# A change to a kernel

A Trainium2 kernel in Tile for eight cores. Each change is traced through the code before it is run; then its result is given, and at the end why.

## The inputs

From the reference program:

~~~python
D_MODEL = 1024
BATCH = 1
SEQ = 512
DEPTH = 2
GRID_W = 64
CTX_LEN = 256
N_EVEN = (DEPTH + 1) // 2
N_ODD = DEPTH // 2
S5_WIDTH = D_MODEL // 2
S5_H = 16
S5_GROUPS = S5_WIDTH // S5_H
S5_P = 64
CONV_WIDTH = D_MODEL - S5_WIDTH
CONV_K = 31
IN_EVEN = S5_WIDTH + 2 * CONV_WIDTH
POOL_WINDOWS = (2, 4, 8, 16)
POOL_GROUPS = len(POOL_WINDOWS)
POOL_CH = D_MODEL // POOL_GROUPS
D_FF = 4 * D_MODEL
N_MOD = 6
EPS = 1e-6
DT_MIN = 1e-3
DT_MAX = 1e-1
LAMBDA_RE_MAX = -1e-4
kernel_name = 'hybrid_s5_conformer_pool_dit'
~~~

The reference program's inputs, by name, type and shape, before any split over the cores:

~~~text
x: bfloat16 [1, 512, 1024]
c: bfloat16 [1, 1024]
ctx: bfloat16 [1, 256, 1024]
c_ctx: bfloat16 [1024]
w_ada: bfloat16 [2, 1024, 6144]
b_ada: bfloat16 [2, 6144]
norm_mix_g: bfloat16 [2, 1024]
norm_mlp_g: bfloat16 [2, 1024]
w_in: bfloat16 [1, 1024, 1536]
w_out: bfloat16 [1, 1024, 1024]
s5_lam_re: bfloat16 [1, 2, 32, 64]
s5_lam_im: bfloat16 [1, 2, 32, 64]
s5_log_step: bfloat16 [1, 2, 32]
s5_b_re: bfloat16 [1, 2, 32, 64, 16]
s5_b_im: bfloat16 [1, 2, 32, 64, 16]
s5_c_re: bfloat16 [1, 2, 32, 16, 64]
s5_c_im: bfloat16 [1, 2, 32, 16, 64]
s5_d: bfloat16 [1, 512]
s5_w_glu: bfloat16 [1, 512, 512]
conv_w: bfloat16 [1, 31, 512]
conv_b: bfloat16 [1, 512]
conv_ln_g: bfloat16 [1, 512]
conv_ln_b: bfloat16 [1, 512]
pool_w: bfloat16 [1, 4, 256, 256]
pool_b: bfloat16 [1, 4, 256]
pool_scale: bfloat16 [1, 1024]
mlp_w1: bfloat16 [2, 1024, 4096]
mlp_w2: bfloat16 [2, 4096, 1024]
final_g: bfloat16 [1024]
~~~

## The kernel

This version passes the check below. Parts that the changes do not touch are left out, as marked.

~~~python
import math
import ml_dtypes
import numpy as np
import concourse.bass as bass
from concourse import mybir
A = mybir.AluOpType
F = mybir.ActivationFunctionType
AX = mybir.AxisListType
BF = mybir.dt.bfloat16
F32 = mybir.dt.float32
ALL = [list(range(8))]
CORES = ("core_a", "core_b", "hbm")
PI = math.pi
MAGIC = 12582912.0
RSQ_C = 1.8352577676715825e-20
I32 = mybir.dt.int32
TURN = 6.2831845
EPS = 1e-6
def input_shard_spec():
    return {
        "ctx": (None, CORES, None),
        "c": (None, CORES),
# ... lines 23 to 37 left out
def _tables():
# ... lines 39 to 41 left out
    def emb(pos):
        ang = pos.astype(np.float32)[:, None] * omega[None, :]
        return np.concatenate([np.sin(ang), np.cos(ang)], axis=-1)
# ... lines 45 to 47 left out
    selb = np.zeros((128, 8, 4, 64), np.float32)
# ... lines 49 to 52 left out
    id2 = np.tile(np.eye(64, dtype=np.float32), (2, 1))
# ... lines 54 to 64 left out
    idx = np.tile(kvn.ravel()[None], (128, 1))
# ... lines 66 to 79 left out
    for r in range(8):
        edge[r, :8] = pos[(64 * r - 8 + np.arange(8)) % 512]
        edge[r, 8:] = pos[(64 * r + 64 + np.arange(8)) % 512]
        for gi, win in enumerate((2, 4, 8, 16)):
            left = win // 2
            right = win - 1 - left
            for t in range(64):
# ... lines 87 to 89 left out
                for s in range(lo, hi + 1):
                    pmat[r, s - (64 * r - 8), gi, t] += 1.0 / (hi - lo + 1)
                pmat[r, t + 8, gi, t] -= 1.0
    return (
        eye,
        selm.reshape(128, -1).astype(bf),
        big,
        selb.reshape(128, -1).astype(bf),
        pos.astype(bf),
        edge.astype(bf),
        pmat.reshape(8, 80, 256).astype(bf),
    )
def kernel(tc, ins, outs):
    nc = tc.nc
    V, S, G, T = nc.vector, nc.scalar, nc.gpsimd, nc.tensor
# ... lines 105 to 107 left out
    big_d = nc.inline_tensor(big_np, name="tab_big")
    selb_d = nc.inline_tensor(selb_np, name="tab_selb")
    pos_d = nc.inline_tensor(pos_np, name="tab_pos")
    edge_d = nc.inline_tensor(edge_np, name="tab_edge")
    pmat_d = nc.inline_tensor(pmat_np, name="tab_pmat")
    pid = nc.partition_id()
    with (
        tc.sbuf_pool(name="sb", bufs=1) as sb,
        tc.psum_pool(name="ps", bufs=8) as pp,
    ):
        n_alloc = [0]
        scope = [None]
        def ps(shape, dt=F32):
            return pp.tile(shape, dt, tag="ps", name="ps")
        def new(shape, dt=F32, name="t", pool=None):
            n_alloc[0] += 1
            return (pool or scope[0] or sb).tile(shape, dt, name=f"{name}_{n_alloc[0]}")
        def tt(eng, out, a, b, op):
            return eng.tensor_tensor(out=out, in0=a, in1=b, op=op)
        def stt(out, a, s, b, op0, op1):
            return V.scalar_tensor_tensor(out=out, in0=a, scalar=s, in1=b, op0=op0, op1=op1)
        def ts(eng, out, a, s1, s2, op0, op1=None):
            if op1 is None:
                return eng.tensor_scalar(out=out, in0=a, scalar1=s1, scalar2=None, op0=op0)
            return eng.tensor_scalar(out=out, in0=a, scalar1=s1, scalar2=s2, op0=op0, op1=op1)
        def act(out, in_, func, **kw):
            return S.activation(out=out, in_=in_, func=func, **kw)
        link = [None, None]
        def chained(inst):
            if link[0] is not None:
                after(inst, link[0])
            link[1] = inst
            return inst
        def chain():
            link[0] = link[1]
        def free():
            link[0] = None
        def mm(out, lhsT, rhs, start=True, stop=True):
            return chained(T.matmul(out, lhsT=lhsT, rhs=rhs, start=start, stop=stop))
        def flip(out, in_, identity):
            return chained(T.transpose(out, in_, identity))
        def bc(ap, axis, n):
            ap = ap.unsqueeze(axis)
            shape = list(ap.shape)
            shape[axis] = n
            return ap.to_broadcast(shape)
        def after(inst, dep):
            tc.add_manual_dep(
                inst if isinstance(inst, mybir.Instruction) else inst.ins,
                (dep if isinstance(dep, mybir.Instruction) else dep.ins).name,
                mybir.DependencyInfo(mybir.DependencyClass.Sync, mybir.DependencyReason.DATA),
            )
        def order(dep, inst):
            after(inst, dep)
            return inst
        minus_half = sb.tile([128, 1], F32, name="minus_half")
        V.memset(minus_half[:], -0.5)
        def rsq1(out, mean_sq):
            n = out.shape[0]
            ts(V, out, mean_sq, EPS, None, A.add)
            return tt(G, out, out, minus_half[0:n], A.pow)
        def rsq(y, mean_sq, x, t):
            ts(V, x, mean_sq, EPS, None, A.add)
            ts(V, y.bitcast(I32), x.bitcast(I32), 1, 0x7FFFFFFF, A.logical_shift_right, A.bitwise_xor)
            ts(V, y, y, RSQ_C, None, A.mult)
            for _ in range(2):
                tt(V, t, y, y, A.mult)
                stt(t, t, -0.5, x, A.mult, A.mult)
                done = stt(y, t, 1.5, y, A.add, A.mult)
            return done
        sq, aq = nc.sync, nc.scalar
        early = tc.sbuf_pool(name="early", bufs=1)
        scope[0] = early.__enter__()
        warm = new([128, 1], F32, "warm", sb)
        V.memset(warm[:], 0.0)
# ... lines 183 to 185 left out
        behind = [None]
        def load(q, out, in_, small=False):
            inst = q.dma_start(out=out, in_=in_)
            last_load[:] = [inst]
            if behind[0] is not None:
                after(inst, behind[0])
                if small:
                    return
                if len(paced) >= 2:
                    after(inst, paced[-2])
                paced.append(inst)
        def loads_behind(trigger):
            behind[0] = trigger
# ... lines 199 to 206 left out
        pos = new([64, 1024], BF, "pos")
        hx = new([16, 1024], BF, "hx")
        ex = new([16, 1024], BF, "ex")
        rba = new([128, 128], BF, "rba", sb)
        V.memset(rba[96:128, :], 0.0)
        rbb = new([128, 128], BF, "rbb", sb)
        V.memset(rbb[:], 0.0)
        lst = new([128, 2], BF, "lst")
        eye = new([128, 192], BF, "eye", sb)
        big = new([128, big_np.shape[1]], BF, "big", sb)
        pmt_ = new([80, 256], BF, "pmt", sb)
        bt = new([128, 2, 4, 16], BF, "bt")
        ctl = new([128, 2, 2, 64], BF, "ctl")
        win = new([128, 8, 1536], BF, "win")
        dsk = new([32, 2], BF, "dsk")
        selm = new([128, 2, 192], BF, "selm")
        selb = new([128, 8, 256], BF, "selb")
        wglu = new([64, 8, 512], BF, "wglu", sb)
        wout = new([128, 8, 1024], BF, "wout", sb)
# ... lines 226 to 235 left out
        load(pq_, rcw[15:16, 0:64], cw[1920:1984].unsqueeze(0))
        load(sq, tk[0:64], ins["x"][0][bass.ds(pid * 64, 64)])
        load(sq, pos[:], pos_d[bass.ds(pid * 64, 64)])
        load(sq, hb[64:96, :], ins["ctx"][0])
        load(sq, big[:], big_d[:])
# ... lines 241 to 259 left out
        for h_ in range(2, 6):
            load(sq, win[:, :, 256 * h_ : 256 * h_ + 256], wv[:, :, 256 * h_ : 256 * h_ + 256])
        def load_ada(l, c0):
            load(sq, wada[:, l, c0 : c0 + 2048], ins["w_ada"][l][:, c0 : c0 + 2048])
        def load_out(i):
            r0_, half = 4 * (i // 2), i % 2
            b0 = 512 * half + 64 * r0_
            load(
                sq,
                wout[64 * half : 64 * half + 64, r0_ : r0_ + 4],
                ins["w_out"][0][b0 : b0 + 256].rearrange("(r p) c -> p r c", p=64),
            )
        w1v = [ins["mlp_w1"][l].rearrange("(k p) f -> p k f", p=128) for l in range(2)]
        w2v = [ins["mlp_w2"][l].rearrange("(k p) f -> p k f", p=128) for l in range(2)]
        def load_mlp(v, l, w, n):
            for h_ in range(2):
                load(sq, w[l][:, n * h_ : n * h_ + n], v[l][:, n * h_ : n * h_ + n])
# ... lines 277 to 305 left out
        cat = new([128, 8, 80], BF, "cat", sb)
        a2r = [new([128, 8, n], F32, f"a2r{i}", sb) for i, n in enumerate((32, 48))]
        open_ = [None, 0, None]
        def exchange(*shared):
            if open_[0] is not None:
                open_[2].__exit__(None, None, None)
            if shared:
                open_[2] = tc.collective(replica_groups=ALL, shared_outs=list(shared), sems=len(shared))
                open_[0], open_[1] = open_[2].__enter__(), 0
        def send(dst, src, **pattern):
            col, n = open_[0], open_[1]
            open_[1] += 1
            inc = col.remote_dma_broadcast_einops(dst, src, remote_sem=col.sems[n], **pattern)
            col.wait_inc(col.sems[n], inc, acquire=[dst])
            return col.triggers[-1]
        SPREAD = "R p S f -> S p R f"
        GATHER = "R p f -> S p R f"
        hi, lo = slice(64, 128), slice(0, 64)
# ... lines 324 to 351 left out
        def taps(p, a):
            return tt(
                G,
                cdiag[:, a : a + 8, p],
                bc(id2, 1, 8),
                bc(cwh[:, p, a : a + 8], 2, 64),
                A.mult,
            )
# ... lines 360 to 431 left out
        for h_ in range(2):
            p_ = ps([128, 4, 96])
            pn.append(p_)
            for k in range(4):
                c0 = 512 * h_ + 128 * k
                mm(p_[:, k], hb[:, c0 : c0 + 128], dr[:])
        mod1 = new([128, 16, 2], F32, "mod1")
        mod_in = V.tensor_reduce(
            out=mod1[:].rearrange("p m e -> p (m e)"),
            in_=a1r[:].rearrange("p r f -> p f r"),
            axis=AX.X,
            op=A.add,
        )
# ... lines 445 to 447 left out
        for i in range(4):
            for k in (i, 4 + i):
                for e, (a_, b_) in enumerate(((0, 64), (64, 96))):
                    src = pn[k // 4][:, k % 4, a_:b_]
                    g_, b1_ = gsc[:, k, e : e + 1], mod1[:, k, e : e + 1]
                    if k < 4:
                        nm_done = ts(V, nm[:, k, a_:b_], src, g_, b1_, A.mult, A.add)
                    else:
                        nm_act = act(nm[:, k, a_:b_], src, F.Identity, scale=g_, bias=b1_)
        order(nm_done, ts(V, fk[:], fa[:], MAGIC, MAGIC, A.add, A.subtract))
        fa_done = order(taps_done, tt(G, fa[:], fa[:], fk[:], A.subtract))
        pt = ps([128, 2, 128], BF)
# ... lines 460 to 468 left out
        for k_ in range(8):
            k = 4 * (k_ % 2) + k_ // 2
            for m in range(4):
                u_ = mm(pu[m][:], win[:, k, 128 * m : 128 * m + 128], nm[:, k, :], start=(k_ == 0), stop=(k_ == 7))
                if m == 0 and k_ == 0:
                    after(u_, ct_done)
        us = new([64, 8, 96], BF, "us")
        for m in range(4):
            for e in range(2):
                dst, src = us[:, 2 * m + e, :], pu[m][64 * e : 64 * e + 64]
                if m < 2:
                    us_act = S.copy(dst, src)
                else:
                    us_done = V.tensor_copy(dst, src)
        loads_behind(us_done)
        send(ur[:], us[:], rearrange=SPREAD)
        load(sq, selb[:].rearrange("p t c -> p (t c)"), selb_d[:])
        order(taps_done, G.tensor_copy(selu[:, :, 112:128], id2[0:64].rearrange("p (g h) -> p g h", g=4)))
        sn = new([128, 4, 96], F32, "sn")
        cn = new([128, 4, 96], F32, "cn")
        order(us_act, act(fk[:], fa[:], F.Abs))
        order(us_act, act(sn[:], fa[:], F.Sin, scale=TURN))
        order(us_act, act(cn[:], fk[:], F.Sin, scale=-TURN, bias=hpi[:]))
        gel = new([128, 4], F32, "gel")
        gel_done = act(gel[:], cn[:, :, 95], F.Gelu_apprx_tanh)
        order(dr_done, tt(V, sh2[:], sh_[:], sh_[:], A.mult))
        lre_k = new([128, 4, 18], F32, "lrek")
        lim_k = new([128, 4, 18], F32, "limk")
        nlim_k = new([128, 4, 18], F32, "nlimk")
        order(nm_done, tt(V, lre_k[:], c1[:], mag[:], A.mult))
        order(nm_done, tt(V, lim_k[:], s1[:], mag[:], A.mult))
        ts(V, nlim_k[:], lim_k[:], -1.0, None, A.mult)
        cos1, ni = c1[:, :, 17], lim_k[:, :, 17]
        order(nm_done, tt(V, nr[:], em1[:], cos1, A.mult))
# ... lines 503 to 518 left out
        for gl in range(2):
            r_ = slice(64 * gl, 64 * gl + 64)
            V.tensor_copy(bbh[r_, :, :, gl, :], bb[r_])
        order(taps_done, tt(G, kd[:, :, 7, :], bc(eye16[:], 1, 2), bc(dsk[:], 2, 16), A.mult))
        cb = new([128, 1], F32, "cb", sb)
# ... lines 524 to 528 left out
        def replicate():
            return V.tensor_copy(bbq[:], bc(bbh[:].rearrange("p i j g h -> p (i j) (g h)"), 2, 4))
        def outer(eng, out, l, m, n, w):
            return tt(eng, out, bc(l, 3, w), bc(m, 2, n), A.mult)
        def first(dep, *args):
            after(outer(*args), dep)
        e_ = [new([128, 4, 8, 16], BF, f"e{i}") for i in range(4)]
        first(nm_done, V, e_[0][:], lre_k[:, :, 9:17], bb[:, 0], 8, 16)
        first(nm_done, V, e_[1][:], nlim_k[:, :, 9:17], bb[:, 1], 8, 16)
        first(nm_done, V, e_[3][:], lim_k[:, :, 9:17], bb[:, 0], 8, 16)
        gt = new([128, 2, 4, 9, 16], BF, "gt")
        g0 = new([128, 4, 9, 16], F32, "g0")
        g1 = new([128, 4, 9, 16], F32, "g1")
        g2 = new([128, 4, 9, 16], F32, "g2")
        g3 = new([128, 4, 9, 16], F32, "g3")
        outer(G, g0[:], lre_k[:, :, 0:9], ct[:, 0], 9, 16)
        outer(G, g1[:], lim_k[:, :, 0:9], ct[:, 1], 9, 16)
        order(us_done, tt(G, gt[:, 0], g0[:], g1[:], A.subtract))
        outer(G, g2[:], nlim_k[:, :, 0:9], ct[:, 0], 9, 16)
        chain()
        pv = ps([128, 4, 64])
        pg = ps([128, 4, 64])
        def gated(p_, o):
            for m in range(4):
                for k in range(8):
                    mm(
                        p_[:, m, :],
                        win[:, k, o + 128 * m : o + 128 * m + 128],
                        nm[:, k, 0:64],
                        start=(k == 0),
                        stop=(k == 7),
                    )
# ... lines 561 to 563 left out
        thg = new([128, 4, 64], BF, "thg")
        order(gel_done, act(thg[:], pg[:], F.Tanh, scale=0.5))
        vs = new([64, 8, 64], BF, "vs")
        vsv = vs[:].rearrange("p (m e) t -> p m e t", e=2)
        for e in range(2):
            r_ = slice(64 * e, 64 * e + 64)
            v_done = stt(vsv[:, :, e, :], thg[r_], 1.0, pv[r_], A.add, A.mult)
        first(v_done, V, e_[2][:], lre_k[:, :, 9:17], bb[:, 1], 8, 16)
        v_sent = send(vr[:], vs[:], rearrange=SPREAD)
        loads_behind(v_done)
        for c0 in (2048, 4096):
            load_ada(0, c0)
        load(sq, rbb[56:64, 64:128], ins["conv_ln_g"][0].rearrange("(m p) -> m p", p=64), True)
        load(sq, rbb[64:72, 64:128], ins["conv_ln_b"][0].rearrange("(m p) -> m p", p=64), True)
        load(sq, rbb[16:32, :], ins["norm_mlp_g"][:].rearrange("l (m p) -> (l m) p", p=128), True)
        load(sq, rbb[32:40, :], ins["pool_scale"][0].rearrange("(m p) -> m p", p=128), True)
        load(sq, rbb[40:48, :], ins["pool_b"][0].rearrange("m (a p) -> (m a) p", p=128), True)
        load(sq, rbb[48:56, :], ins["final_g"][:].rearrange("(m p) -> m p", p=128), True)
        load(sq, hx[0:8, :], ins["x"][0][bass.ds(((pid + 7) & 7) * 64 + 56, 8)], True)
        load(sq, hx[8:16, :], ins["x"][0][bass.ds(((pid + 1) & 7) * 64, 8)], True)
        load(sq, ex[:], edge_d[bass.ds(pid, 1)].rearrange("o p f -> (o p) f"), True)
        load(sq, pmt_[:], pmat_d[bass.ds(pid, 1)].rearrange("o p f -> (o p) f"), True)
        load(sq, wglu[:], ins["s5_w_glu"][0].rearrange("(r p) c -> p r c", p=64))
        for i in range(2):
            load_out(i)
        order(v_done, replicate())
        order(v_sent, outer(G, g3[:], lre_k[:, :, 0:9], ct[:, 1], 9, 16))
        gt_done = order(v_sent, tt(G, gt[:, 1], g2[:], g3[:], A.subtract))
        chain()
        uu = new([128, 4, 128], BF, "uu")
        pu4 = ps([128, 4, 8, 12])
        urv = ur[:].rearrange("p r (c t) -> p t r c", t=8)
        for g in range(4):
            for t in range(8):
                o = 16 * (7 - t)
                mm(pu4[:, g], selu[0:64, g, o : o + 128], urv[:, t], start=(t == 0), stop=(t == 7))
        S.copy(uu[:, :, 32:96].rearrange("p g (r c) -> p g r c", c=8), pu4[:, :, :, 0:8])
# ... lines 601 to 612 left out
        for i in range(2):
            for d in range(2):
                cols = slice(0, 96) if d == 0 else slice(32, 128)
                for q in range(2):
                    j = 2 * d + q
# ... lines 618 to 623 left out
        chain()
        hi, lo = slice(64, 128), slice(0, 64)
        chain()
        vrf = vr[:].rearrange("p r (t e) -> p e (r t)", e=2)
# ... lines 628 to 630 left out
        yv_padded = []
        def pads(r_):
            G.tensor_copy(yv[r_, 1:8, 0:8], yv[r_, 0:7, 64:72])
            yv_padded.append(G.tensor_copy(yv[r_, 0:7, 72:80], yv[r_, 1:8, 8:16]))
            return yv_padded[-1]
        def conv():
            pcv = ps([128, 256])
            for k2 in range(16):
# ... lines 639 to 644 left out
                )
            yvt = yv[hi, :, 8:72].rearrange("p s (t e) -> p e s t", e=2)
            for e in range(2):
                r_ = slice(64 * e, 64 * e + 64)
                act(yvt[:, e], pcv[r_].rearrange("p (s t) -> p s t", s=8), F.Identity, bias=cb[r_])
            pads_done = pads(hi)
            order(pads_done, tt(G, hx[:], hx[:], ex[:], A.add))
        cat2 = new([128, 8, 80], BF, "cat2", sb)
        def to_tokens(r_):
            send(cat[r_], yv[r_], rearrange=SPREAD)
            loads_behind(yv_padded[-1])
        kk = new([128, 2, 12, 16], BF, "kk")
        pk = ps([128, 2, 15, 16])
        mm(pk[:], eye32[:].rearrange("p c h -> p (c h)"), kd[:], stop=False)
        for d in range(2):
            o = 0 if d == 0 else 7
            off = 1 if d == 0 else 0
            for q in range(2):
                for i in range(2):
                    mm(
                        pk[:, q, o : o + 8, :],
                        bbq[:, 4 * i + 2 * d + q].rearrange("p c h -> p (c h)"),
                        gt[:, i, 2 * d + q, off : off + 8, :],
                        start=False,
                        stop=(d == 1 and q == 1 and i == 1),
                    )
        for c in range(4):
            r_ = slice(32 * c, 32 * c + 32)
            order(et_done, S.copy(kk[r_], pk[r_, :, c : c + 12, :]))
        chain()
        conv()
        to_tokens(hi)
        xr, xi = pst[0], pst[1]
        cosr, sinr = cn[:], sn[:]
        r0 = fa
        r1 = fk
        r2 = new([128, 4, 96], F32, "r2")
        r3 = new([128, 4, 96], F32, "r3")
        w_ = new([128, 2, 4, 96], F32, "wst")
        tt(V, r0[:], xr[:], cosr, A.mult)
        tt(V, r1[:], xi[:], sinr, A.mult)
        order(gt_done, tt(G, w_[:, 0], r0[:], r1[:], A.add))
        tt(V, r3[:], xr[:], sinr, A.mult)
        tt(V, r2[:], xi[:], cosr, A.mult)
        wst_done = tt(V, w_[:, 1], r2[:], r3[:], A.subtract)
        z_ = new([128, 2, 4, 96], F32, "zst")
        for d in range(2):
            for i in range(2):
                d0 = decay[:, 2 * d : 2 * d + 2].rearrange("p q n -> p (q n)")
                d1 = w_[:, i, 2 * d : 2 * d + 2].rearrange("p q n -> p (q n)")
                o_ = z_[:, i, 2 * d : 2 * d + 2].rearrange("p q n -> p (q n)")
                if d == 1:
                    d0, d1, o_ = d0[:, ::-1], d1[:, ::-1], o_[:, ::-1]
                V.tensor_tensor_scan(out=o_, data0=d0, data1=d1, initial=0.0, op0=A.mult, op1=A.add)
        st = new([128, 2, 4, 64], BF, "st")
        for d in range(2):
            js = slice(2 * d, 2 * d + 2)
            cs_ = slice(31, 95) if d == 0 else slice(1, 65)
            eng = V if d else G
            for i in range(2):
                a, b = (cosr, sinr) if i == 0 else (sinr, cosr)
                ta = r0[:, js, 0:64] if i == 0 else r2[:, js, 0:64]
                tb = r1[:, js, 0:64] if i == 0 else r3[:, js, 0:64]
                tt(eng, ta, z_[:, 0, js, cs_], a[:, js, cs_], A.mult)
                tt(eng, tb, z_[:, 1, js, cs_], b[:, js, cs_], A.mult)
                st_done = tt(eng, st[:, i, js, :], ta, tb, A.subtract if i == 0 else A.add)
        chain()
        mt = new([128, 4, 128], BF, "mt")
        pmt = ps([128, 2, 2, 128])
        for gl in range(2):
            for a in range(2):
                mm(
                    pmt[:, :, gl, :],
                    selm[:, gl, 64 - 64 * a : 192 - 64 * a],
                    kk[:, :, 4 * a : 4 * a + 8, :],
                    start=(a == 0),
# ... lines 721 to 726 left out
        def ada2(l):
            n = 48 if l else 32
            p_ = ps([128, n])
            for m in range(n):
                c0 = 128 * m + (0 if l else 2048)
                mm(p_[:, m : m + 1], wada[:, l, c0 : c0 + 128], cs[:, 0:1])
            a2_copied[:] = [S.copy(a2s[l][:], p_[:])]
        def send2(l):
            sent = send(a2r[l][:], a2s[l][:], repeat=GATHER)
            if l:
                loads_behind(sent)
        chain()
        vecs = new([128, 128], F32, "vecs", sb)
        pt = ps([128, 128], BF)
        flip(pt[:], rbb[:], ident)
        S.copy(vecs[:], pt[:])
        gmlp = [vecs[:, 16 + 8 * i : 24 + 8 * i] for i in range(2)]
        pscale, pbias, fing = vecs[:, 32:40], vecs[:, 40:48], vecs[:, 48:56]
        lng, lnb = vecs[64:128, 56:64], vecs[64:128, 64:72]
        lnh = new([128, 16], F32, "lnh", sb)
        ts(V, lnh[hi, 0:8], lng, 0.5, None, A.mult)
        ts(V, lnh[hi, 8:16], lnb, 0.5, None, A.mult)
        chain()
        ada2(0)
        send2(0)
        for i in range(2, 4):
            load_out(i)
        ya = new([128, 4, 64], BF, "ya")
        for gl in range(2):
            py = ps([128, 2, 64])
            r_ = slice(64 * gl, 64 * gl + 64)
            for q in range(2):
                g = 2 * q + gl
                mm(py[:, q], mt[:, g, :], uu[:, g, 32:96], start=True, stop=False)
                for d in range(2):
                    off = 0 if d == 0 else 1
                    for i in range(2):
                        mm(
                            py[:, q],
                            gt[r_, i, 2 * d + q, off : off + 8, :].rearrange("p t h -> p (t h)"),
                            st[r_, i, 2 * d + q, :],
                            start=False,
                            stop=(d == 1 and i == 1),
                        )
            act(ya[:].rearrange("p (q g) c -> p q g c", q=2)[:, :, gl, :], py[:], F.Gelu_apprx_tanh)
        chain()
        pm = ps([128, 80])
        for r in range(8):
            mm(pm[hi, :], mean_m[hi, 0:64], cat[hi, r, :], start=(r == 0), stop=(r == 7))
        xc = new([128, 8, 80], F32, "xc", sb)
        tt(V, xc[hi], cat[hi], bc(pm[hi, :], 1, 8), A.subtract)
        xsq = new([128, 8, 80], BF, "xsq", sb)
        tt(V, xsq[hi], xc[hi], xc[hi], A.mult)
        chain()
        chain()
        pyb = ps([64, 8, 64])
        for t in range(8):
            tr = 7 - t
            for g in range(4):
                mm(pyb[:, t, :], selb[:, tr, 64 * g : 64 * g + 64], ya[:, g, :], start=(g == 0), stop=(g == 3))
        pm2 = ps([128, 80])
        for r in range(8):
            mm(pm2[hi, :], mean_m[hi, 0:64], xsq[hi, r, :], start=(r == 0), stop=(r == 7))
        chain()
        for half in range(2):
            src = pyb[:].rearrange("p t (s c) -> p s c t", s=8)[:, 4 * half : 4 * half + 4]
            dst = yv[lo, 4 * half : 4 * half + 4, 8:72].rearrange("p s (c t) -> p s c t", t=8)
            S.copy(dst, src)
        pads(lo)
        to_tokens(lo)
        load_mlp(w1v, 0, w1, 4)
        for c0 in (0, 2048, 4096):
            load_ada(1, c0)
        chain()
        hT = new([128, 8, 80], F32, "hT", sb)
        pht = []
        for k2 in range(2):
            ph = ps([128, 4, 80])
            for k in range(4):
                c0 = 128 * (4 * k2 + k)
                mm(ph[:, k, :], hb[:, c0 : c0 + 128], halo, stop=False)
                mm(ph[:, k, :], hx[:, c0 : c0 + 128], halo2, start=False)
            pht.append(ph)
        chain()
        mods = [new([128, n], F32, "mod", sb) for n in (32, 48)]
        def reduce(l):
            V.tensor_reduce(out=mods[l][:], in_=a2r[l][:].rearrange("p r f -> p f r"), axis=AX.X, op=A.add)
            tt(V, mods[l][:], mods[l][:], bada[:, 16:48] if l == 0 else bada[:, 48:96], A.add)
        gate1 = [mods[0][:, 0:8], mods[1][:, 16:24]]
        gate2 = [mods[0][:, 24:32], mods[1][:, 40:48]]
        shm = [mods[0][:, 8:16], mods[1][:, 24:32]]
        scm = [mods[0][:, 16:24], mods[1][:, 32:40]]
        sc1l1 = mods[1][:, 8:16]
        gs, b1 = [], []
        for l in range(2):
            gs.append(new([128, 8], F32, "gs", sb))
            b1.append((new([128, 8], BF, "shm", sb), new([128, 4], F32, "b1", sb)))
        gsp = new([128, 8], F32, "gsp", sb)
        gps = new([128, 8], F32, "gps", sb)
        gpb = new([128, 8], F32, "gpb", sb)
        gpg = new([128, 8], F32, "gpg", sb)
        def vectors(l):
            reduce(l)
            stt(gs[l][:], scm[l], 1.0, gmlp[l], A.add, A.mult)
            return V.tensor_copy(b1[l][0][:], shm[l])
        vectors(0)
        rstd = new([128, 80], F32, "rstd", sb)
        rt_ = [new([128, 80], F32, "rt", sb) for _ in range(2)]
        rsq(rstd[hi], pm2[hi, :], rt_[0][hi], rt_[1][hi])
        xl = new([128, 8, 80], BF, "xl", sb)
        tl = new([128, 8, 80], BF, "tl", sb)
        for h_ in range(2):
            rs_ = slice(4 * h_, 4 * h_ + 4)
            tt(V, xc[hi, rs_], xc[hi, rs_], bc(rstd[hi, :], 1, 4), A.mult)
        for r in range(8):
            g_, b_ = lnh[hi, r : r + 1], lnh[hi, 8 + r : 9 + r]
            if r < 4:
                ts(V, xl[hi, r, :], xc[hi, r, :], g_, b_, A.mult, A.add)
            else:
                act(xl[hi, r, :], xc[hi, r, :], F.Identity, scale=g_, bias=b_)
        early.__exit__(None, None, None)
        late = tc.sbuf_pool(name="late", bufs=1, reuse_waits="tile")
        scope[0] = late.__enter__()
        def bias1(l):
            sb16, bl = b1[l]
            pb1 = ps([128, 4])
            for f in range(4):
                for k in range(8):
                    mm(pb1[:, f : f + 1], w1[l][:, k, 128 * f : 128 * f + 128], sb16[:, k : k + 1], start=(k == 0), stop=(k == 7))
            (S.copy if l else V.tensor_copy)(bl[:], pb1[:])
        pgl = ps([128, 4, 80])
        for m in range(4):
            for r in range(8):
                mm(pgl[:, m, :], wglu[:, r, 128 * m : 128 * m + 128], cat[lo, r, :], start=(r == 0), stop=(r == 7))
        yh = new([64, 8, 80], BF, "yh")
        ts(V, yh[:], cat[lo], 0.5, None, A.mult)
        tg = new([64, 8, 80], BF, "tg")
        tgv = tg[:].rearrange("p (m e) t -> p m e t", e=2)
        hiq = [slice(0, 4), slice(4, 8)]
        tl0 = act(tl[hi, hiq[0]], xl[hi, hiq[0]], F.Tanh)
        for e in range(2):
            tg_done = order(tl0, act(tgv[:, :, e, :], pgl[64 * e : 64 * e + 64], F.Tanh, scale=0.5))
        tl1 = order(tg_done, act(tl[hi, hiq[1]], xl[hi, hiq[1]], F.Tanh))
        for k2 in range(2):
            order(tl1, S.copy(hT[:, 4 * k2 : 4 * k2 + 4], pht[k2][:]))
        c0 = stt(cat2[hi, hiq[0]], tl[hi, hiq[0]], 1.0, xl[hi, hiq[0]], A.add, A.mult)
        c1 = order(c0, stt(cat2[lo], tg[:], 1.0, yh[:], A.add, A.mult))
        order(c1, stt(cat2[hi, hiq[1]], tl[hi, hiq[1]], 1.0, xl[hi, hiq[1]], A.add, A.mult))
        root0 = new([64, 2], F32, "root0")
        act(root0[:, 0:1], tg[:, 7, 79:80], F.Sqrt, scale=0.0)
        outs_ = [(0, 2), (2, 4), (4, 6), (6, 7), (7, 8)]
        cuts = [(0, 2), (2, 4), (4, 6), (6, 8)]
        def received(p, n, width):
            return (
                scope[0]
                .tile([128, 640 * n], BF, name=f"prcv{p}")[:, 0 : 8 * n * width]
                .rearrange("p (r f) -> p r f", r=8)
            )
        rcv0 = [received(p, b - a, 80) for p, (a, b) in enumerate(outs_)]
        gathered = [
            (
                [scope[0].tile([128, 8, b - a, 64], BF, name=f"na{l}{a}") for a, b in cuts],
# ... lines 889 to 893 left out
        exchange(
            *(t_[:] for t_ in (*gathered[0][0], gathered[0][1], a2r[1])),
            *rcv0,
            *(t_[:] for t_ in (*gathered[1][0], gathered[1][1])),
        )
        h1 = new([128, 8, 80], F32, "h1")
        hg1 = new([128, 8, 64], BF, "hg1")
        sq1 = new([128, 8, 64], BF, "sq1")
        p_st = ps([128, 64])
        def stat1(k):
            mm(p_st[:], inv[:], sq1[:, k, :], start=(k == 0), stop=(k == 7))
        for k in range(8):
            po = ps([128, 80])
# ... lines 907 to 909 left out
            if k % 2:
                ts(V, hg1[:, k, :], h1[:, k, 8:72], gs[0][:, k : k + 1], None, A.mult)
            else:
                act(hg1[:, k, :], h1[:, k, 8:72], F.Copy, scale=gs[0][:, k : k + 1])
            act(sq1[:, k, :], h1[:, k, 8:72], F.Square)
            if k >= 3:
# ... lines 916 to 920 left out
        free()
        def root(p_):
            r_ = new([128, 64], F32, "rms")
            act(r_[:], p_[:], F.Sqrt, bias=epsb[:])
            V.reciprocal(r_[:], r_[:])
            return r_
        def mlp(l, hg, root_, width, pad, done, mid=None):
            bl = b1[l][1]
            def part(fs, a, b):
                for f in fs:
                    chain()
                    for k in range(a, b):
                        m_ = mm(
                            ph_[f][:],
                            w1[l][:, k, 128 * f : 128 * f + 128],
                            na[where[k][0]][:, :, where[k][1], :],
                            start=(k == 0),
                            stop=(k == 7),
                        )
# ... lines 940 to 942 left out
                    na[p][:].rearrange("p r k t -> p r (k t)"),
                    hg[:, a:b].rearrange("p k t -> p (k t)"),
                    repeat=GATHER,
                )
            ph_ = [ps([128, 512]) for _ in range(4)]
            hid = scope[0].tile([128, 4, 512], BF, name="hid")
            raf = ra[:].rearrange("p r t -> p (r t)")
            where = {k: (p, k - a) for p, (a, b) in enumerate(cuts) for k in range(a, b)}
            part(range(4), 0, 2)
            sent = send(ra[:], root_()[:], repeat=GATHER)
            if mid:
                loads_behind(sent)
                load_mlp(w2v, 0, w2, 2)
            for f in range(4):
                part((f,), 2, 8)
                if f == 0 and mid:
                    chain()
                    v_last = mid()
                rs = scope[0].tile([128, 512], F32, name="rs", bufs=2)
                rs_ = tt(V, rs[:], ph_[f][:], raf, A.mult)
                if mid and f == 1:
                    after(rs_, v_last)
                rl = scope[0].tile([128, 512], BF, name="rl", bufs=2)
                act(rl[:], rs[:], F.Relu, bias=bl[:, f : f + 1])
                hid_done = tt(V, hid[:, f], rl[:], rl[:], A.mult)
            if mid:
                for k in range(8):
                    order(hid_done, ts(V, poolw[:, k], poolw[:, k], gsp[:, k : k + 1], None, A.mult))
            free()
            src, rcv = [], []
            for p, (a, b) in enumerate(outs_):
                n = b - a
                src.append(
                    scope[0]
                    .tile([128, 640 * n], BF, name=f"psrc{p}")[:, 0 : 8 * n * width]
                    .rearrange("p (r k t) -> p r k t", r=8, k=n)
                )
                rcv.append(received(p, n, width) if l else rcv0[p])
            if l:
                exchange(*rcv, og[0][:], og[1][:])
            def add_up(p):
                a, b = outs_[p]
                pq = ps([128, b - a, width])
                for r in range(8):
                    mm(pq[:].rearrange("p k t -> p (k t)"), ident, rcv[p][:, r], start=(r == 0), stop=(r == 7))
                for k in range(a, b):
                    done(k, pq[:, k - a, :])
# ... lines 990 to 993 left out
            for p, (a, b) in enumerate(outs_):
# ... lines 995 to 997 left out
                for k in range(a, b):
                    e = k - a
                    if k < 4:
                        po = early_[k]
                    else:
                        po = ps([128, 512])
                        for f in range(4):
# ... lines 1005 to 1007 left out
                    if pad or k % 2 == 1:
                        S.copy(dst, pov)
                    else:
                        V.tensor_copy(dst, pov)
                    if pad:
# ... lines 1013 to 1015 left out
                if p >= 3:
                    add_up(p - 3)
            if mid:
                bias1(1)
            for p in range(2, len(outs_)):
                add_up(p)
        h1b = new([128, 8, 64], F32, "h1b")
        h1g = new([128, 8, 64], F32, "h1g")
        g2g = new([128, 8], F32, "g2g")
        def prepare():
            ada2(1)
            send2(1)
            load(sq, poolw[:], ins["pool_w"][0].rearrange("g (a p) c -> p (g a) c", p=128))
            load_mlp(w1v, 1, w1, 4)
            load_mlp(w2v, 1, w2, 2)
            vectors(1)
            stt(gsp[:], sc1l1, 1.0, gmix[1], A.add, A.mult)
            tt(V, gps[:], gate1[1], pscale, A.mult)
            tt(V, gpb[:], gps[:], pbias, A.mult)
            vdone = tt(V, gpg[:], gps[:], gs[1][:], A.mult)
            order(vdone, tt(V, h1b[:], h1[:, :, 8:72], bc(gpb[:], 2, 64), A.add))
            tt(V, g2g[:], gate2[0], gs[1][:], A.mult)
            tt(G, h1g[:], h1b[:], bc(gs[1][:], 2, 64), A.mult)
            return vdone
        h2h = new([128, 8, 80], BF, "h2h")
        h2b = new([128, 8, 64], F32, "h2b")
        h2g = new([128, 8, 64], F32, "h2g")
        sq2 = new([128, 8, 80], BF, "sq2")
        rest = []
        second_last = []
        def second(k, sum_):
            second_last[:] = [stt(h2h[:, k, :], sum_, gate2[0][:, k : k + 1], h1[:, k, :], A.mult, A.add)]
            act(sq2[:, k, :], h2h[:, k, :], F.Square)
            rest.append((k, sum_))
            if k < 4:
                scaled(k, sum_)
        def scaled(k, sum_):
            stt(h2g[:, k, :], sum_[:, 8:72], g2g[:, k : k + 1], h1g[:, k, :], A.mult, A.add)
        mlp(0, hg1, lambda: root(p_st), 80, 8, second, prepare)
        p_s2 = ps([80, 1])
        ppl = [ps([80, 2, 256]) for _ in range(2)]
        for k in range(8):
            mm(ppl[k // 4][:, (k // 2) % 2], h2h[:, k, :], poolw[:, k, :], start=(k % 2 == 0), stop=(k % 2 == 1))
            mm(p_s2[:], sq2[:, k, :], inv[:, 0:1], start=(k == 0), stop=(k == 7))
        rp = new([80, 1], F32, "rp")
        rsq1(rp[:], p_s2[:])
        for k, sum_ in rest[4:]:
            scaled(k, sum_)
        qs = new([80, 4, 256], BF, "qs")
        S.mul(qs[:, 0:2], ppl[0][:], rp[:])
        ts(V, qs[:, 2:4], ppl[1][:], rp[:], None, A.mult)
        h3 = new([128, 8, 64], F32, "h3")
        h3g = new([128, 8, 64], BF, "h3g")
# ... lines 1069 to 1080 left out
        for k in range(8):
            order(h3_done, ts(G, dgf[:, k], ident, fing[:, k : k + 1], None, A.mult))
        sqf = new([128, 8, 64], BF, "sqf")
        def last(k, sum_):
            stt(h4[:, k, :], sum_, gate2[1][:, k : k + 1], h3[:, k, :], A.mult, A.add)
            act(sqf[:, k, :], h4[:, k, :], F.Square)
        def stat3():
            for k, sum_ in rest:
                order(h3_done, stt(h2b[:, k, :], sum_[:, 8:72], gate2[0][:, k : k + 1], h1b[:, k, :], A.mult, A.add))
            for k, pq in adds:
                order(h3_done, stt(h3[:, k], pq, gps[:, k : k + 1], h2b[:, k], A.mult, A.add))
                act(sq3[:, k], h3[:, k], F.Square)
                mm(p_s3[:], inv[:], sq3[:, k, :], start=(k == 0), stop=(k == 7))
            return root(p_s3)
        mlp(1, h3g, stat3, 64, 0, last)
        pfr = ps([64, 1])
        for k in range(8):
# ... lines 1098 to 1101 left out
        for p in range(2):
# ... lines 1103 to 1105 left out
            if p == 0:
                S.mul(os_[p][:], po[:].rearrange("p k c -> p (k c)"), rf[:])
            else:
                ts(V, os_[p][:], po[:].rearrange("p k c -> p (k c)"), rf[:], None, A.mult)
            send(og[p][:], os_[p][:], repeat=GATHER)
        exchange()
        for p in range(2):
            (sq if p == 0 else aq).dma_start(
                out=outs[0][0][:, 512 * p : 512 * p + 512].rearrange("(r p) c -> p r c", p=64), in_=og[p][:]
            )
        late.__exit__(None, None, None)
~~~

## The check

Each version is built for the chip and then run in the instruction-level simulator with its race detector on. The run must end, and the outputs must be finite and agree with the reference within bounds. A version can fail by a data race, a semaphore race, a deadlock, NaN or inf, wrong values, a read of memory that it has not written, or a refusal by the build. The simulator fills memory that was never written with NaN and refuses most reads of bytes that still belong to an earlier tile. Tile gives a tile its slot at its first write; tiles of one tag take their slots in the order in which the code first writes them, while other ready work may be reordered; a deadlock over slots is found when the kernel is built. The race detector takes semaphore waits and drains, with what follows from them, as order. Queue order serves between TensorE's matmuls and transposes, except in the row-tile case below; on another engine it does not order a compute instruction's write after an earlier compute instruction's read, whatever the distance. It also counts as data races, when nothing orders them, two engines on one PSUM bank and 32-partition quadrant, reads included; two matmuls from different row tiles of one tiling mode into one bank and quadrant; and two Pool instructions in which different Q7 cores both read or both write the same 16 partitions, the cores being counted from each operand's start partition. A wait on an engine's compute instruction covers its earlier compute instructions. Most reads of SBUF or PSUM bytes last written under another tensor's name are refused, padding included.

## Change 1, to the kernel above

~~~diff
--- before.py
+++ after.py
@@ -166,8 +166,8 @@
             n = out.shape[0]
             ts(V, out, mean_sq, EPS, None, A.add)
             return tt(G, out, out, minus_half[0:n], A.pow)
-        def rsq(y, mean_sq, x, t):
-            ts(V, x, mean_sq, EPS, None, A.add)
+        def rsq(y, mean_sq, x, t, dep):
+            order(dep, ts(V, x, mean_sq, EPS, None, A.add))
             ts(V, y.bitcast(I32), x.bitcast(I32), 1, 0x7FFFFFFF, A.logical_shift_right, A.bitwise_xor)
             ts(V, y, y, RSQ_C, None, A.mult)
             for _ in range(2):
@@ -482,7 +482,16 @@
                     us_done = V.tensor_copy(dst, src)
         loads_behind(us_done)
         send(ur[:], us[:], rearrange=SPREAD)
-        load(sq, selb[:].rearrange("p t c -> p (t c)"), selb_d[:])
+        load(sq, rbb[56:64, 64:128], ins["conv_ln_g"][0].rearrange("(m p) -> m p", p=64), True)
+        load(sq, rbb[64:72, 64:128], ins["conv_ln_b"][0].rearrange("(m p) -> m p", p=64), True)
+        load(sq, rbb[16:32, :], ins["norm_mlp_g"][:].rearrange("l (m p) -> (l m) p", p=128), True)
+        load(sq, rbb[32:40, :], ins["pool_scale"][0].rearrange("(m p) -> m p", p=128), True)
+        load(sq, rbb[40:48, :], ins["pool_b"][0].rearrange("m (a p) -> (m a) p", p=128), True)
+        load(sq, rbb[48:56, :], ins["final_g"][:].rearrange("(m p) -> m p", p=128), True)
+        load(sq, hx[0:8, :], ins["x"][0][bass.ds(((pid + 7) & 7) * 64 + 56, 8)], True)
+        load(sq, hx[8:16, :], ins["x"][0][bass.ds(((pid + 1) & 7) * 64, 8)], True)
+        load(sq, ex[:], edge_d[bass.ds(pid, 1)].rearrange("o p f -> (o p) f"), True)
+        load(sq, pmt_[:], pmat_d[bass.ds(pid, 1)].rearrange("o p f -> (o p) f"), True)
         order(taps_done, G.tensor_copy(selu[:, :, 112:128], id2[0:64].rearrange("p (g h) -> p g h", g=4)))
         sn = new([128, 4, 96], F32, "sn")
         cn = new([128, 4, 96], F32, "cn")
@@ -573,19 +582,9 @@
         loads_behind(v_done)
         for c0 in (2048, 4096):
             load_ada(0, c0)
-        load(sq, rbb[56:64, 64:128], ins["conv_ln_g"][0].rearrange("(m p) -> m p", p=64), True)
-        load(sq, rbb[64:72, 64:128], ins["conv_ln_b"][0].rearrange("(m p) -> m p", p=64), True)
-        load(sq, rbb[16:32, :], ins["norm_mlp_g"][:].rearrange("l (m p) -> (l m) p", p=128), True)
-        load(sq, rbb[32:40, :], ins["pool_scale"][0].rearrange("(m p) -> m p", p=128), True)
-        load(sq, rbb[40:48, :], ins["pool_b"][0].rearrange("m (a p) -> (m a) p", p=128), True)
-        load(sq, rbb[48:56, :], ins["final_g"][:].rearrange("(m p) -> m p", p=128), True)
-        load(sq, hx[0:8, :], ins["x"][0][bass.ds(((pid + 7) & 7) * 64 + 56, 8)], True)
-        load(sq, hx[8:16, :], ins["x"][0][bass.ds(((pid + 1) & 7) * 64, 8)], True)
-        load(sq, ex[:], edge_d[bass.ds(pid, 1)].rearrange("o p f -> (o p) f"), True)
-        load(sq, pmt_[:], pmat_d[bass.ds(pid, 1)].rearrange("o p f -> (o p) f"), True)
+        load(sq, selb[:].rearrange("p t c -> p (t c)"), selb_d[:])
+        load_out(0)
         load(sq, wglu[:], ins["s5_w_glu"][0].rearrange("(r p) c -> p r c", p=64))
-        for i in range(2):
-            load_out(i)
         order(v_done, replicate())
         order(v_sent, outer(G, g3[:], lre_k[:, :, 0:9], ct[:, 1], 9, 16))
         gt_done = order(v_sent, tt(G, gt[:, 1], g2[:], g3[:], A.subtract))
@@ -678,12 +677,12 @@
         cosr, sinr = cn[:], sn[:]
         r0 = fa
         r1 = fk
-        r2 = new([128, 4, 96], F32, "r2")
-        r3 = new([128, 4, 96], F32, "r3")
+        r2 = g0[:].rearrange("p j k h -> p (j k h)")[:, 0:384].rearrange("p (j n) -> p j n", j=4)
+        r3 = g1[:].rearrange("p j k h -> p (j k h)")[:, 0:384].rearrange("p (j n) -> p j n", j=4)
         w_ = new([128, 2, 4, 96], F32, "wst")
         tt(V, r0[:], xr[:], cosr, A.mult)
         tt(V, r1[:], xi[:], sinr, A.mult)
-        order(gt_done, tt(G, w_[:, 0], r0[:], r1[:], A.add))
+        tt(V, w_[:, 0], r0[:], r1[:], A.add)
         tt(V, r3[:], xr[:], sinr, A.mult)
         tt(V, r2[:], xi[:], cosr, A.mult)
         wst_done = tt(V, w_[:, 1], r2[:], r3[:], A.subtract)
@@ -705,7 +704,8 @@
                 a, b = (cosr, sinr) if i == 0 else (sinr, cosr)
                 ta = r0[:, js, 0:64] if i == 0 else r2[:, js, 0:64]
                 tb = r1[:, js, 0:64] if i == 0 else r3[:, js, 0:64]
-                tt(eng, ta, z_[:, 0, js, cs_], a[:, js, cs_], A.mult)
+                after_ = order if d == 0 else (lambda dep, inst: inst)
+                after_(gt_done, tt(eng, ta, z_[:, 0, js, cs_], a[:, js, cs_], A.mult))
                 tt(eng, tb, z_[:, 1, js, cs_], b[:, js, cs_], A.mult)
                 st_done = tt(eng, st[:, i, js, :], ta, tb, A.subtract if i == 0 else A.add)
         chain()
@@ -749,7 +749,7 @@
         chain()
         ada2(0)
         send2(0)
-        for i in range(2, 4):
+        for i in range(1, 3):
             load_out(i)
         ya = new([128, 4, 64], BF, "ya")
         for gl in range(2):
@@ -794,8 +794,9 @@
             S.copy(dst, src)
         pads(lo)
         to_tokens(lo)
+        load_out(3)
         load_mlp(w1v, 0, w1, 4)
-        for c0 in (0, 2048, 4096):
+        for c0 in (0, 2048):
             load_ada(1, c0)
         chain()
         hT = new([128, 8, 80], F32, "hT", sb)
@@ -809,8 +810,10 @@
             pht.append(ph)
         chain()
         mods = [new([128, n], F32, "mod", sb) for n in (32, 48)]
-        def reduce(l):
-            V.tensor_reduce(out=mods[l][:], in_=a2r[l][:].rearrange("p r f -> p f r"), axis=AX.X, op=A.add)
+        def reduce(l, dep=None):
+            r_ = V.tensor_reduce(out=mods[l][:], in_=a2r[l][:].rearrange("p r f -> p f r"), axis=AX.X, op=A.add)
+            if dep is not None:
+                after(r_, dep)
             tt(V, mods[l][:], mods[l][:], bada[:, 16:48] if l == 0 else bada[:, 48:96], A.add)
         gate1 = [mods[0][:, 0:8], mods[1][:, 16:24]]
         gate2 = [mods[0][:, 24:32], mods[1][:, 40:48]]
@@ -825,23 +828,26 @@
         gps = new([128, 8], F32, "gps", sb)
         gpb = new([128, 8], F32, "gpb", sb)
         gpg = new([128, 8], F32, "gpg", sb)
-        def vectors(l):
-            reduce(l)
+        def vectors(l, first_=True):
+            if first_:
+                reduce(l)
             stt(gs[l][:], scm[l], 1.0, gmlp[l], A.add, A.mult)
             return V.tensor_copy(b1[l][0][:], shm[l])
-        vectors(0)
+        v0_done = vectors(0)
         rstd = new([128, 80], F32, "rstd", sb)
         rt_ = [new([128, 80], F32, "rt", sb) for _ in range(2)]
-        rsq(rstd[hi], pm2[hi, :], rt_[0][hi], rt_[1][hi])
+        rsq(rstd[hi], pm2[hi, :], rt_[0][hi], rt_[1][hi], v0_done)
         xl = new([128, 8, 80], BF, "xl", sb)
         tl = new([128, 8, 80], BF, "tl", sb)
         for h_ in range(2):
             rs_ = slice(4 * h_, 4 * h_ + 4)
             tt(V, xc[hi, rs_], xc[hi, rs_], bc(rstd[hi, :], 1, 4), A.mult)
+        yh = new([64, 8, 80], BF, "yh")
+        yh_done = ts(V, yh[:], cat[lo], 0.5, None, A.mult)
         for r in range(8):
             g_, b_ = lnh[hi, r : r + 1], lnh[hi, 8 + r : 9 + r]
             if r < 4:
-                ts(V, xl[hi, r, :], xc[hi, r, :], g_, b_, A.mult, A.add)
+                order(yh_done, ts(V, xl[hi, r, :], xc[hi, r, :], g_, b_, A.mult, A.add))
             else:
                 act(xl[hi, r, :], xc[hi, r, :], F.Identity, scale=g_, bias=b_)
         early.__exit__(None, None, None)
@@ -858,8 +864,6 @@
         for m in range(4):
             for r in range(8):
                 mm(pgl[:, m, :], wglu[:, r, 128 * m : 128 * m + 128], cat[lo, r, :], start=(r == 0), stop=(r == 7))
-        yh = new([64, 8, 80], BF, "yh")
-        ts(V, yh[:], cat[lo], 0.5, None, A.mult)
         tg = new([64, 8, 80], BF, "tg")
         tgv = tg[:].rearrange("p (m e) t -> p m e t", e=2)
         hiq = [slice(0, 4), slice(4, 8)]
@@ -952,20 +956,20 @@
             sent = send(ra[:], root_()[:], repeat=GATHER)
             if mid:
                 loads_behind(sent)
+                load_ada(1, 4096)
                 load_mlp(w2v, 0, w2, 2)
             for f in range(4):
                 part((f,), 2, 8)
-                if f == 0 and mid:
+                if f == 1 and mid:
                     chain()
-                    v_last = mid()
+                    mid[0]()
                 rs = scope[0].tile([128, 512], F32, name="rs", bufs=2)
                 rs_ = tt(V, rs[:], ph_[f][:], raf, A.mult)
-                if mid and f == 1:
-                    after(rs_, v_last)
                 rl = scope[0].tile([128, 512], BF, name="rl", bufs=2)
                 act(rl[:], rs[:], F.Relu, bias=bl[:, f : f + 1])
                 hid_done = tt(V, hid[:, f], rl[:], rl[:], A.mult)
             if mid:
+                mid[1](hid_done)
                 for k in range(8):
                     order(hid_done, ts(V, poolw[:, k], poolw[:, k], gsp[:, k : k + 1], None, A.mult))
             free()
@@ -1028,7 +1032,9 @@
             load(sq, poolw[:], ins["pool_w"][0].rearrange("g (a p) c -> p (g a) c", p=128))
             load_mlp(w1v, 1, w1, 4)
             load_mlp(w2v, 1, w2, 2)
-            vectors(1)
+        def prepare2(hid_done):
+            reduce(1, hid_done)
+            vectors(1, False)
             stt(gsp[:], sc1l1, 1.0, gmix[1], A.add, A.mult)
             tt(V, gps[:], gate1[1], pscale, A.mult)
             tt(V, gpb[:], gps[:], pbias, A.mult)
@@ -1051,7 +1057,7 @@
                 scaled(k, sum_)
         def scaled(k, sum_):
             stt(h2g[:, k, :], sum_[:, 8:72], g2g[:, k : k + 1], h1g[:, k, :], A.mult, A.add)
-        mlp(0, hg1, lambda: root(p_st), 80, 8, second, prepare)
+        mlp(0, hg1, lambda: root(p_st), 80, 8, second, (prepare, prepare2))
         p_s2 = ps([80, 1])
         ppl = [ps([80, 2, 256]) for _ in range(2)]
         for k in range(8):
~~~

### Trace

1. The hunks, in the diff's order.
 - `rsq` takes `dep` and orders its first V op behind it.
 - The ten small loads (`rbb`, `hx`, `ex`, `pmt_`) move up behind `us_done`; `selb` moves down behind `v_done`.
 - `load_out` indices are respread.
 - `r2`/`r3` become views of `g0`/`g1`; `w_[:, 0]` moves from G to V.
 - `load_ada(1, 4096)` moves into the first `mlp`.
 - `reduce`/`vectors` are split, and `v0_done` is named.
 - `yh` and its write move up, above `early.__exit__`.
 - `prepare` is split in two; `mid` becomes a pair, called at `f == 1` and after the loop.

2. `rsq`. The printed call is `rsq(rstd[hi], pm2[hi, :], rt_[0][hi], rt_[1][hi], v0_done)`, five arguments for five parameters. `vectors(0)` returns the `tensor_copy`, an instruction. That copy needs `a2r[0]`, sent by `send2(0)`, which does not depend on `rstd`. No cycle. Calls in left-out lines cannot be judged.

3. The small loads. `rbb` is zeroed by two V memsets written well above, under the same name, so the loads follow as tracked writes. `hx` and `ex` are read by `tt(G, hx[:], hx[:], ex[:], A.add)` in `conv()`, after both placements. `vecs` is built by `flip(pt[:], rbb[:], ident)`, later still. `selb` is loaded behind `v_done` and first read by `pyb`, far below. Each load is traced before its reader.

4. `load_out`. Before: 0, 1 | 2, 3. After: 0 | 1, 2 | 3. For i = 3, `r0_ = 4`, `half = 1`, so it writes `wout[64:128, 4:8]`, as before. All four quarters are written once and before the `po` loop that would read `wout` (partly left out). This closes.

5. `r2`/`r3`. `g0` is [128, 4, 9, 16], 576 fp32 per partition; the view takes 0:384 as 4 x 96. Is `g0` still needed? Its reader is `tt(G, gt[:, 0], g0[:], g1[:], A.subtract)`, traced earlier on the same tile, so Tile puts the WAR wait before V's write. `r3` is written before `r2`, both wholly, before any read. In the state loop d = 0 touches js 0:2 on G and d = 1 touches js 2:4 on V. Trip d = 0, i = 0 writes `r0[:, 0:2, 0:64]`; the last, d = 1, i = 1, writes `r2[:, 2:4, 0:64]` on V after V's read for `wst_done`, a tracked WAR. The bytes are fp32 in SBUF, legal for both engines.

6. `after_`. For d = 0 it is `order`, for d = 1 a lambda returning `inst`. `gt_done` waits only on `v_sent` and its data, neither of which depends on the state loop. No cycle.

7. `mlp` with the pair. `if mid:` is true for a tuple and false for the `None` of layer 1. Sends in layer 0: four cuts take sems 0 to 3, `ra` 4, `send2(1)` 5, then the `rcv0` parts. `exchange` lists four, then `gathered[0][1]`, then `a2r[1]`, then `rcv0`. Calling `mid[0]()` at f = 1 instead of 0 keeps the order. The new `load_ada(1, 4096)` is traced before `ada2(1)` reads `wada[:, 1, 4096:6144]`, so that read is ordered behind it.

8. `prepare2`. Is `gsp` written before the `poolw` scaling? `mid[1](hid_done)` stands before the `for k in range(8)` loop, so yes. `b1[1]` is written by `vectors(1, False)` before `bias1(1)`. `mods[1]` is written by `reduce(1, hid_done)`. `hid_done` needs `ph_`, `raf` and layer 0's bias, none from `reduce(1)`. `h1b`, `h1g` and `g2g` are written before `second` and `scaled` are traced. The removed `after(rs_, v_last)` was a scheduling edge; the data edges remain.

9. `yh`. The new lines are `yh = new([64, 8, 80], BF, "yh")` and its `ts(V, ...)`, above `early.__exit__(None, None, None)`. `new` uses `(pool or scope[0] or sb)`, with no pool given here, and `scope[0]` is still `early`. So `yh` is now a tile of `early`, where before it belonged to `late`. `order(yh_done, ...)` on `xl` is itself harmless.

10. Who reads `yh`? `stt(cat2[lo], tg[:], 1.0, yh[:], A.add, A.mult)`, which follows the exit and the opening of `late`. Does another printed value cross the exit this way? `xl`, `tl`, `hT`, `mods`, `rstd`, `cat` and `cat2` all name `sb` explicitly. `yh` is the printed tile that crosses it without `sb`.

11. Which writers can take those 1280 bytes per partition? `late` reuses the space of `early`: `tg` is written before the `stt` because the `stt` reads it. `na` and `rcv0` are large `late` tiles that other cores write. Another core's `na` send needs its own `cat2` and not this core's `cat2`. It is held back only by what the exchange and `reuse_waits="tile"` wait for.

12. Could the release cover the late read? If the release of `yh` counts accesses traced after the pool has closed, overlapping tiles wait for the `stt`, and only an overlap of `tg` with `yh` would make a cycle. If it counts those up to the exit, nothing protects the bytes, and the read can find another tile's data or a closed tile. The printed lines do not settle which holds. The code's care in giving crossing tiles to `sb` speaks for the second.

13. Weighing. Steps 2 to 8 close. The one open fault is `yh`, read after its pool has closed. The likeliest form is a refused read of bytes no longer owned by `yh`; a builder refusal of the released tile, or a slot deadlock, is next. A pass is possible if the release tracks later accessors.

Verdict before the run: it reads memory that it has not written, or goes out of bounds (chance of passing: 35 in 100).

### Result

The version deadlocked.

~~~text
concourse.bass_interp.DeadlockException: Deadlock detected!
Core 0, ins I-912, BassTilePoolBoundary (release boundary of pool early) from kernel.py::853 deadlocked waiting for instruction I-957, InstTensorScalarPtr from kernel.py::128 to complete in instruction I-912
Core 0, ins I-912, BassTilePoolBoundary (release boundary of pool early) from kernel.py::853 deadlocked waiting for instruction I-1973, BassTileRelease from test.py::544 to start in instruction I-912
Core 0, ins I-913, BassTilePoolBoundary (alloc boundary of pool late) from kernel.py::855 deadlocked waiting for instruction I-912, BassTilePoolBoundary (release boundary of pool early) from kernel.py::853 to start in instruction I-913
Core 0, ins I-951, InstActivation from kernel.py::134 deadlocked waiting for instruction I-913, BassTilePoolBoundary (alloc boundary of pool late) from kernel.py::855 to complete in instruction I-951
Core 0, ins I-952, InstActivation from kernel.py::134 deadlocked waiting for instruction I-913, BassTilePoolBoundary (alloc boundary of pool late) from kernel.py::855 to complete in instruction I-952
Core 0, ins I-952, InstActivation from kernel.py::134 deadlocked waiting for instruction I-951, InstActivation from kernel.py::134 to start in instruction I-952
Core 0, ins I-953, InstActivation from kernel.py::134 deadlocked waiting for instruction I-952, InstActivation from kernel.py::134 to complete in instruction I-953
Core 0, ins I-954, InstTensorCopy from kernel.py::875 deadlocked waiting for instruction I-953, InstActivation from kernel.py::134 to complete in instruction I-954
Core 0, ins I-955, InstTensorCopy from kernel.py::875 deadlocked waiting for instruction I-953, InstActivation
~~~

## Trying a fix

Step 9 found this fault. I-957, the `InstTensorScalarPtr` that the `early` release boundary I-912 awaits, is likely the `cat2[lo]` read of `yh`. Its `tg` operand comes from activations such as I-951, held by `late` boundary I-913, which awaits I-912. `yh` must outlive `early`: allocate it in `sb`.

~~~diff
--- before.py
+++ after.py
@@ -843,5 +843,5 @@
             rs_ = slice(4 * h_, 4 * h_ + 4)
             tt(V, xc[hi, rs_], xc[hi, rs_], bc(rstd[hi, :], 1, 4), A.mult)
-        yh = new([64, 8, 80], BF, "yh")
+        yh = new([64, 8, 80], BF, "yh", sb)
         yh_done = ts(V, yh[:], cat[lo], 0.5, None, A.mult)
         for r in range(8):
~~~

With `yh` in `sb`, no printed reader after the exit holds `early` open, so the cycle is gone and the early write of `yh` stays. The tile takes 8 * 80 * 2 = 1280 bytes per partition; `late` no longer holds them, and `early` has lost 3072 with `r2` and `r3`, so space should suffice. The remaining risk is a second fault in the moved loads or the split `prepare`, which the deadlock may have hidden. Chance of passing: 85 in 100.

The patched version passed the check.

The run confirms that allocating `yh` in `sb` removes the deadlock, and that no second fault was hidden behind it; the patched version was not run on a chip. The patch cures the fault for the check: it adds no order and keeps the whole change, the early write of `yh` included. It gives up 1280 bytes per partition that `sb` holds throughout. The moved loads and the split `prepare` were not tested alone.

## Why change 1 failed

The rule is the language's: a tile's release depends on all its accessors, those traced after its pool has closed included. The message adds that the release boundary of `early` as a whole waits for such an access, and that the alloc boundary of `late` waits for that boundary and holds back activations that need `late`; it names pools and no addresses. The patch changes only the pool of `yh`, and its pass bears out that the read of `yh` for `cat2[lo]` closed the cycle through `tg`. Before the change `yh` was created after `scope[0] = late.__enter__()`, so it was a tile of `late` and no printed read after the exit held `early` open.

On a chip. The build stops while the instructions are being ordered, so no program exists and nothing reaches a chip.

The trace in hindsight. Steps 9 and 10 found the right tile and reader. Step 12 went wrong: it said that with later accessors counted "only an overlap of `tg` with `yh` would make a cycle", and took "The code's care in giving crossing tiles to `sb`" as evidence for unprotected bytes. The message shows a boundary for the whole pool, in which an overlap of `tg` with `yh` does not enter. Step 13 therefore ranked a refused read above a deadlock, and its last sentence is false: a release that tracks later accessors is the case that deadlocked, not one that could pass.

Step 11 asks which writers could take the bytes of `yh`; the cycle does not turn on that. Step 3 miscounts: of the two printed memsets only `V.memset(rbb[:], 0.0)` zeroes `rbb`, while the other clears part of `rba`; its conclusion stands with the one.

The conclusions of steps 7 and 8 on the split `prepare` hold, as the patched version passed with those lines unchanged.

To carry over. When a tile's creation moves above the closing of a scoped pool, check which pool the helper picks and whether any later access to that tile, read or write, also waits, directly or through other work, for a tile of a pool whose opening waits for that closing; if so, the release of the first pool waits for work that waits for it.
